# A change to a kernel

A Trainium2 kernel in Tile for eight cores. Each change is traced through the code before it is run; then its result is given, and at the end why.

## The inputs

From the reference program:

~~~python
D_MODEL = 1024
BATCH = 1
SEQ = 1024
DEPTH = 1
CHUNK = 64
HEAD_DIM = 64
M_HEADS = 4
R_HEADS = 6
W_HEADS = 6
M_WIDTH = M_HEADS * HEAD_DIM
R_WIDTH = R_HEADS * HEAD_DIM
W_WIDTH = W_HEADS * HEAD_DIM
MIX_WIDTH = M_WIDTH + R_WIDTH + W_WIDTH
CONV_WIDTH = 4
W_LORA = 64
A_LORA = 64
G_LORA = 128
D_FF = -(-8 * D_MODEL // (3 * 256)) * 256
M_COLS = 4 * M_WIDTH + 2 * M_HEADS
R_COLS = 4 * R_WIDTH
W_COLS = 3 * W_WIDTH + W_LORA + A_LORA + G_LORA
P_COLS = M_COLS + R_COLS + W_COLS
RMS_EPS = 1e-6
HEAD_LN_EPS = 1e-5
RWKV_LN_EPS = 64e-5
ROPE_BASE = 10000.0
M_INIT = -1e30
kernel_name = "hybrid_mlstm_retention_rwkv7_trunk"
_first_inputs = setup_float32
_narrow_inputs = setup_float32
~~~

The reference program's inputs, by name, type and shape, before any split over the cores:

~~~text
x: bfloat16 [1, 1024, 1024]
w_in: bfloat16 [1, 1024, 3976]
ln1_g: bfloat16 [1, 1024]
ln2_g: bfloat16 [1, 1024]
lnf_g: bfloat16 [1024]
m_conv: bfloat16 [1, 4, 512]
m_b_i: bfloat16 [1, 4]
m_b_f: bfloat16 [1, 4]
m_ln_g: bfloat16 [1, 256]
rw_mu: bfloat16 [1, 1408]
rw_w0: bfloat16 [1, 384]
rw_w_up: bfloat16 [1, 64, 384]
rw_a0: bfloat16 [1, 384]
rw_a_up: bfloat16 [1, 64, 384]
rw_g_up: bfloat16 [1, 128, 384]
rw_k_k: bfloat16 [1, 384]
rw_k_a: bfloat16 [1, 384]
rw_r_k: bfloat16 [1, 384]
rw_ln_g: bfloat16 [1, 384]
rw_ln_b: bfloat16 [1, 384]
w_out: bfloat16 [1, 1024, 1024]
w_gate: bfloat16 [1, 1024, 2816]
w_up: bfloat16 [1, 1024, 2816]
w_down: bfloat16 [1, 2816, 1024]
~~~

## The kernel

This version passes the check below. Parts that the changes do not touch are left out, as marked.

~~~python
import numpy as np
import concourse.bass as bass
from concourse import mybir
from concourse.libnrt import CoreAddress, logical_to_physical_core_id
from concourse.replica_groups import get_dma_mask_from_physical
BF = mybir.dt.bfloat16
F32 = mybir.dt.float32
ACT = mybir.ActivationFunctionType
ALU = mybir.AluOpType
AX = mybir.AxisListType
GROUPS = [list(range(8))]
CORE8 = ("core_a", "core_b", "hbm")
T = 128
MC, RC, WC = 0, 1032, 2568
NF = 11
EM05 = float(np.exp(-0.5))
def input_shard_spec():
    return {
        "w_gate": (None, None, "hbm"),
        "w_up": (None, None, "hbm"),
        "w_down": (None, "hbm", None),
    }
def _target(arm, r):
    base = arm.logical - arm.logical % 8
    dst = logical_to_physical_core_id(base + r, arm.node_id_4)
    ca = CoreAddress.from_physical(dst)
    return dict(
        pid=ca.pnc,
        routing_id=ca.rid,
        dma_engine_mask=get_dma_mask_from_physical(arm.pa.phys, dst),
    )
def _count(mask):
    return bin(mask).count("1")
def _bf(a):
    import ml_dtypes
    return np.ascontiguousarray(np.asarray(a, np.float32)).astype(ml_dtypes.bfloat16)
# ... lines 37 to 52 left out
        row = np.arange(128)[:, None]
# ... lines 54 to 64 left out
C_STR, C_INCL, C_BD, C_ROT, C_LV = 128, 640, 768, 896, 1024
C_CEN = C_LV + 7 * 64
C_SEL6 = C_CEN + 128
C_SEL2 = C_SEL6 + 384
N_CBF = C_SEL2 + 2
def _const_f32():
    s = np.arange(128)[:, None]
    t = np.arange(128)[None, :]
    mb = np.where(s <= t, 0.0, -1e30)
    hot = np.zeros((128, 4, 128))
    for h in range(4):
        hot[h, h, :] = 1.0
    return np.concatenate([mb, np.eye(128), hot.reshape(128, 512)], axis=1).astype(np.float32)
F_MB, F_ID = 0, 128
N_CF = 768
def _percore():
    theta = 1.0 / (10000.0 ** np.linspace(0.0, 1.0, 32))
    rope = np.zeros((8, 128, 4, 3, 128))
    sc = np.zeros((8, 128, 64))
    d = np.arange(128)
    th = theta[d % 32]
    tl = np.arange(128)
    for c in range(8):
        ang = (128 * c + tl)[None, :] * th[:, None]
        co, si = np.cos(ang), np.sin(ang)
        for j in range(3):
            g = 1.0 - 2.0 ** (-5.0 - (2 * j + d // 64))
            gq = g[:, None] ** (tl + 1.0)[None, :]
            gk = g[:, None] ** (-(tl + 1.0))[None, :] * 0.125
            rope[c, :, 0, j] = co * gq
            rope[c, :, 1, j] = si * gq
            rope[c, :, 2, j] = co * gk
            rope[c, :, 3, j] = si * gk
            sc[c, :, j] = g ** (-128.0 * c)
            sc[c, :, 3 + j] = g ** (128.0 * c)
        for r in range(8):
            sc[c, :, 8 + r] = 1.0 if r < c else 0.0
            for h in range(4):
                sc[c, :, 16 + r * 4 + h] = 0.0 if r < c else -1e30
    return rope.reshape(8, 128, 1536), sc.astype(np.float32)
def kernel(tc, ins, outs):
    with tc.nc.allow_non_contiguous_dma("parameter layouts"), tc.nc.allow_low_precision("bf16 operands"):
        _kernel(tc, ins, outs)
def _kernel(tc, ins, outs):
    nc = tc.nc
    V, S, G, PE, SY = nc.vector, nc.scalar, nc.gpsimd, nc.tensor, nc.sync
    POOL = mybir.EngineType.Pool
# ... lines 112 to 116 left out
    pid_v = V.partition_id()
# ... lines 118 to 120 left out
    ):
        uid = [0]
        slots, free, owner = [], {"w": [], "m": []}, {}
        stream = ["w"]
        def t_(shape, dt=BF, name=None):
            uid[0] += 1
            n = (4 if dt == F32 else 2) * int(np.prod(shape[1:]))
            pool = free[stream[0]]
            best = None
            for f in pool:
                size = slots[f]
                if best is None and n <= size <= n * (1.5 if n < 4096 else 1.2):
                    best = f
            if best is None:
                best = len(slots)
                slots.append(n)
            else:
                pool.remove(best)
            tile_ = sb.tile(shape, dt, name=name or f"t{uid[0]}", tag=f"s{best}", bufs=1)
            owner[id(tile_)] = (best, tile_, stream[0])
            return tile_
        def fr(*tiles):
            for x in tiles:
                if isinstance(x, list):
                    fr(*x)
                else:
                    best, _, st_ = owner[id(x)]
                    free[st_].append(best)
        def join():
            free["w"] += free["m"]
            free["m"] = free["w"]
            stream[0] = "w"
        def p_(shape, dt=F32):
            uid[0] += 1
            tag, n = ("ps", 6) if stream[0] == "w" else ("pm", 2)
            return psp.tile(shape, dt, name=f"p{uid[0]}", tag=tag, bufs=n)
        def mm(out, lhsT, rhs, start=True, stop=True):
            return PE.matmul(out, lhsT, rhs, start=start, stop=stop, skip_group_check=True)
        WARM1, WARM2 = 8, 20
        def warm_pe(n, after):
            pwz = p_([128, 512])
            with tc.issue_after(after.ins):
                for _ in range(n):
                    mm(pwz[:], ident, wz[:])
        agm = t_([128, 8, 338], BF, "agm")
        agr = t_([128, 8, 384], BF, "agr")
        h2all = t_([128, 2, 8, 128], BF, "h2all")
        prt = t_([128, 1024], BF, "prt")
        gat = [nc.dram_tensor(f"gat{r}", [128, 1024], BF) for r in range(1, 8)]
        order_g = (2, 4, 1, 6, 5, 3, 7)
        x_sb = t_([128, 1024])
        pid_sp = SY.partition_id()
        SY.dma_start(out=x_sb[:], in_=ins["x"][0, bass.ds(pid_sp * 128, 128), :])
        xh = t_([24, 1024])
# ... lines 175 to 181 left out
        S.dma_start(out=idt[:], in_=cbf_d[:, 0:128])
        ln1r = t_([8, 128])
        S.dma_start(out=ln1r[:], in_=ins["ln1_g"][0].rearrange("(k p) -> k p", p=128))
        wz = t_([128, 512], BF, "wz")
        G.memset(wz[:], 0.0)
        warm = t_([1, 8], F32)
        V.memset(warm[:], 1.0)
        S.activation(warm[:], warm[:], ACT.Tanh)
        ppr = t_([26, 128])
        ppl = [("rw_mu", 0, 11)] + [(nm, 11 + 3 * i, 3) for i, nm in enumerate(["rw_w0", "rw_a0", "rw_k_k", "rw_k_a", "rw_r_k"])]
        lora = t_([128, 2, 384])
# ... lines 193 to 199 left out
        gup = t_([128, 384])
        SY.dma_start(out=gup[:], in_=ins["rw_g_up"][0])
        wa = t_([128, 8, 1408], BF, "wa")
        wm = t_([128, 8, 1024], BF, "wm")
        wr = t_([128, 8, 1536], BF, "wr")
        w1v = ins["w_in"][0].rearrange("(k p) c -> p k c", p=128)
        def load_w(w, base, a, b):
            SY.dma_start(out=w[:, :, a:b], in_=w1v[:, :, base + a : base + b])
        wg8r = t_([128, 8, 8])
        SY.dma_start(out=wg8r[:], in_=w1v[:, :, 1024:1032])
        wg8 = t_([128, 8, 128], BF, "wg8")
        bif = t_([4, 2])
        SY.dma_start(out=bif[:, 0:1], in_=ins["m_b_i"][0].unsqueeze(1))
        SY.dma_start(out=bif[:, 1:2], in_=ins["m_b_f"][0].unsqueeze(1))
        ppr2 = t_([24, 128])
# ... lines 215 to 217 left out
        cf = t_([128, 256], F32)
        SY.dma_start(out=cf[:], in_=cf_d[:, 0:256])
        hot = t_([4, 4, 128], F32)
        SY.dma_start(out=hot[:], in_=cf_d[0:4, 256:768].rearrange("p (h t) -> p h t", h=4))
        sc = t_([128, 64], F32)
# ... lines 223 to 231 left out
        rope = t_([128, 4, 3, 128])
# ... lines 233 to 237 left out
        rows = t_([128, 256 + 768 + 1024])
# ... lines 239 to 241 left out
        wo = t_([128, 8, 1024], BF, "wo")
        SY.dma_start(out=wo[:], in_=ins["w_out"][0].rearrange("(k p) c -> p k c", p=128))
        wgv = ins["w_gate"][0].rearrange("(k p) c -> p k c", p=128)
        wuv = ins["w_up"][0].rearrange("(k p) c -> p k c", p=128)
        wdv = ins["w_down"][0].rearrange("(f p) c -> p f c", p=128)
        identf = cf[:, F_ID : F_ID + 128]
        mhalf = t_([128, 8], F32)
        G.memset(mhalf[:], -0.5)
        V.memset(wg8[:], 0.0)
        with tc.collective(
            replica_groups=GROUPS,
            shared_outs=[agm[:], agr[:], h2all[:], prt[:]] + [g[:, :] for g in gat],
            sems=11,
        ) as cc:
            s_m, s_r, s_h, s_p = cc.sems[:4]
            s_g = cc.sems[4:]
            def norm_scale(xt, n, rows_):
                junk = t_([rows_, n])
                ss = t_([rows_, 1], F32)
                S.activation(junk[:], xt, ACT.Square, accum_out=ss[:])
                fr(junk)
                rs = t_([rows_, 1], F32)
                V.tensor_scalar(rs[:], ss[:], 1.0 / n, 1e-6, ALU.mult, ALU.add)
                fr(ss)
                rr = t_([rows_, 1], F32)
                G.tensor_tensor(rr[:], rs[:], mhalf[0:rows_, 0:1], ALU.pow)
                fr(rs)
                return rr
            pln = p_([128, 8], BF)
            PE.transpose(pln[:], ln1r[:], ident[0:8, 0:8])
            ln1 = t_([128, 8], F32)
            V.tensor_copy(ln1[:], pln[:])
# ... lines 274 to 329 left out
            def ffn_load(parts, after):
                for dst, src, f0, f1 in parts:
                    d = SY.dma_start(out=dst[:, :, f0:f1], in_=src[:, :, f0:f1])
                    for a_ in after:
                        tc.add_manual_dep(
                            d.ins,
                            a_.ins.name,
                            mybir.DependencyInfo(mybir.DependencyClass.Sync, mybir.DependencyReason.DATA),
                        )
            def proj_cm(out, w, a, t0, t1):
                for k in range(8):
                    mm(out, w[:, k, a : a + 128], hT[:, k, t0:t1], k == 0, k == 7)
            def proj_tm(out, w, a, b):
                for k in range(8):
                    mm(out, hT[:, k, 3:131], w[:, k, a:b], k == 0, k == 7)
            def mix(ps, blk, n, out):
                for j in range(n):
                    t1 = sb.tile([128, 129], F32, tag="mixt", bufs=3)
                    S.activation(t1[:], ps[:, j, :], ACT.Copy, scale=ppf[:, blk + j : 1 + blk + j])
                    V.scalar_tensor_tensor(
                        out[:, j, :], ps[:, j, 1:129], omu[:, blk + j : blk + j + 1], t1[:, 0:128], ALU.mult, ALU.add
                    )
            def proj_w(blk, n, out):
                ps = p_([128, n, 129])
                for j in range(n):
                    proj_cm(ps[:, j, :], wa, (blk + j) * 128, 2, 131)
                mix(ps, blk, n, out)
# ... lines 357 to 436 left out
            scb = t_([128, 8])
            def diagonals(after):
                with tc.issue_after(after.ins):
                    for i in range(4):
# ... lines 441 to 523 left out
            def scores(j, q, out, mask):
                for e in range(2):
                    o = 64 * e
                    ps = p_([128, 2, 128])
                    mm(ps[:, 0, :], bn[o : o + 64, j, :], ar[o : o + 64, j, q, :])
                    mm(ps[:, 1, :], kt[o : o + 64, j, :], ar[o : o + 64, j, q, :])
                    V.tensor_tensor(
                        out[:, e, :, :], ps[:], cb[:, mask : mask + 128].unsqueeze(1).broadcast_to([128, 2, 128]), ALU.mult
                    )
            for j in range(3):
                scores(j, 0, ma[j], C_STR)
            def ab(h):
                return ma[h // 2][:, h % 2, 0, :]
            def ak(h):
                return ma[h // 2][:, h % 2, 1, :]
            def rb(h):
                return mr[h // 2][:, h % 2, 0, :]
            def rkm(h):
                return mr[h // 2][:, h % 2, 1, :]
            proj_w(6, 3, v_)
            fr(wa)
            def transp(srcs):
                ps = p_([128, len(srcs), 128], BF)
                for i, s_ in enumerate(srcs):
                    PE.transpose(ps[:, i, :], s_, ident)
                return ps
# ... lines 550 to 560 left out
            def values():
                pv = p_([128, 3, 128])
                for j in range(3):
                    mm(pv[:, j, :], v_[:, j, :], cb[:, C_CEN : C_CEN + 128])
                S.copy(vtm[:].rearrange("p h e -> p (h e)"), pv[:].rearrange("p j t -> p (j t)"))
                pt = transp([ar[:, j, 0, :] for j in range(3)])
                V.tensor_copy(rhs_[:, :, 1, :], pt[:].rearrange("p j (e d) -> p (j e) d", e=2))
                pav = p_([128, 6, 64])
                for h in range(6):
                    mm(pav[:, h, :], ak(h), vtm[:, h, :])
                S.copy(rhs_[:, :, 0, :], pav[:])
            for l in range(7):
                b = 1 << l
                n = 64 // b
                def half(tl, i, q):
                    return tl[:, i, :].rearrange("p (n two b) -> p n two b", two=2, b=b)[:, :, q, :]
                def halves(tl, q):
                    return tl[:].rearrange("p h (n two b) -> p h n two b", two=2, b=b)[:, :, :, q, :]
                msk = cb[:, C_LV + 64 * l : C_LV + 64 * (l + 1)].rearrange("p (n b) -> p n b", b=b)
# ... lines 580 to 582 left out
                for gI in range(2):
# ... lines 584 to 588 left out
                    for i in range(3):
                        mm(pP[:, i, :, :], ab(3 * gI + i), half(X, i, 0))
                    V.tensor_tensor(halves(Pt, 0), pP[:], msk.unsqueeze(1).broadcast_to([128, 3, n, b]), ALU.mult)
                    pY = p_([128, 3, n, b])
                    for i in range(3):
                        mm(pY[:, i, :, :], Pt[:, i, :], half(Y, i, 1))
                    if l < 6:
                        pX = p_([128, 3, n, b])
                        for i in range(3):
                            mm(pX[:, i, :, :], Y[:, i, :], half(Pt, i, 0))
                        V.tensor_tensor(halves(X, 0), pX[:], halves(X, 0), ALU.add)
                    S.copy(halves(Y, 1), pY[:])
            fr(Xs, Ps)
            for gI in range(2):
                pu = p_([128, 3, 128])
                for i in range(3):
                    mm(pu[:, i, :], Ys[gI][:, i, :], rhs_[:, 3 * gI + i, :, :])
                S.copy(
                    uw[:, :, 3 * gI : 3 * gI + 3, :].rearrange("p a h e -> p h a e"),
                    pu[:].rearrange("p h (a e) -> p h a e", a=2),
                )
            fr(Ys)
            btm = t_([128, 3, 128])
            ktm = t_([128, 3, 128])
            pt = transp([bh[:, j, :] for j in range(3)])
            fr(bh)
            S.copy(btm[:], pt[:])
            pt = transp([kh[:, j, :] for j in range(3)])
            fr(kh)
            S.copy(ktm[:], pt[:])
# ... lines 619 to 793 left out
            V.tensor_tensor(
                rv[:],
                prv[:].rearrange("p (h e) -> p h e", h=6),
                rvm[:].unsqueeze(2).broadcast_to([128, 6, 64]),
                ALU.add,
            )
            fr(rvm)
            prg = p_([128, 384])
            proj_tm(prg[:], wr, 1152, 1536)
            fr(wr, rope)
            tg = t_([128, 384], F32)
            S.activation(tg[:], prg[:], ACT.Tanh, scale=0.5)
            rgg2 = t_([128, 384])
            V.scalar_tensor_tensor(rgg2[:], tg[:], 1.0, prg[:], ALU.add, ALU.mult)
            fr(tg)
            rgg = t_([128, 384])
            V.tensor_scalar(rgg[:], rgg2[:], 0.5, None, ALU.mult)
            fr(rgg2)
            pse = [p_([128, 3, 128]) for _ in range(2)]
            for h in range(6):
                j, o = h // 2, 64 * (h % 2)
                mm(pse[h % 2][:, j, :], rqk[o : o + 64, 3 + j, :], rqk[o : o + 64, j, :])
            rsd = t_([128, 6, 128])
            for e in range(2):
                V.tensor_tensor(
                    rsd[:].rearrange("p (j two) t -> p j two t", two=2)[:, :, e, :],
                    pse[e][:],
                    cb[:, C_INCL : C_INCL + 128].unsqueeze(1).broadcast_to([128, 3, 128]),
                    ALU.mult,
                )
            pyr = p_([128, 6, 64])
            for h in range(6):
                mm(pyr[:, h, :], rsd[:, h, :], rv[:, h, :])
            fr(rsd)
            ryl = t_([128, 384], F32)
            S.copy(ryl[:], pyr[:].rearrange("p h e -> p (h e)"))
            pt = transp([rqk[:, 3 + j, :] for j in range(3)])
            rkt = t_([128, 3, 128])
            S.copy(rkt[:], pt[:])
            prn = p_([128, 3, 128])
            for j in range(3):
                mm(prn[:, j, :], rkt[:, j, :], rv[:, 2 * j : 2 * j + 2, :])
            fr(rv, rkt)
            for hp in range(2):
                o = 64 * hp
                V.tensor_tensor(
                    paym[o : o + 64, 130:322].rearrange("p (j e) -> p j e", j=3),
                    prn[o : o + 64, :, o : o + 64],
                    sc[o : o + 64, 0:3].unsqueeze(2).broadcast_to([64, 3, 64]),
                    ALU.mult,
                )
            stream[0] = "w"
            cc.remote_dma_broadcast_einops(agm[:], paym[:], remote_sem=s_m, repeat="R p f -> S p R f")
            fr(paym)
            cc.wait_inc(s_m, 16, acquire=[agm[:]])
            trig_m = cc.last_trigger
            cc.wait_inc(s_r, 16, acquire=[agr[:]])
            join()
            wg = t_([128, 8, 1408], BF, "wg")
            wu = t_([128, 8, 1408], BF, "wu")
            ffn_load([(wg, wgv, 0, 512), (wg, wgv, 512, 1024), (wg, wgv, 1024, 1408)], [])
            ffn_load([(wu, wuv, 0, 512), (wu, wuv, 512, 1024), (wu, wuv, 1024, 1408)], [trig_r, trig_m])
            for j in range(3):
                scores(j, 1, mr[j], C_INCL)
            pyw = p_([128, 6, 64])
            for h in range(6):
                mm(pyw[:, h, :], rb(h), uw[:, 0, h, :], True, False)
                mm(pyw[:, h, :], rkm(h), vtm[:, h, :], False, True)
            wyl = t_([128, 384], F32)
            S.copy(wyl[:], pyw[:].rearrange("p h e -> p (h e)"))
            pre = p_([128, 3, 128])
            for h in range(6):
                j, o = h // 2, 64 * (h % 2)
                mm(pre[o : o + 64, j, :], uw[:, 1, h, :], rb(h))
            fr(uw)
            reff = t_([128, 3, 128])
            V.tensor_tensor(reff[:], pre[:], ar[:, :, 1, :], ALU.add)
            rks = t_([128, 3, 2])
            G.memset(rks[:], 0.0)
# ... lines 873 to 884 left out
            S.copy(gsb[:], pgg[:])
            wgg = t_([128, 384])
            V.tensor_tensor(wgg[:], gsb[:], rows[:, 256:640], ALU.mult)
            pvu = transp([v_[:, j, :] for j in range(3)])
            bv = t_([128, 384])
            V.tensor_tensor(
                bv[:].rearrange("p (h e) -> p h e", h=6), pvu[:].rearrange("p j (e d) -> p (j e) d", e=2), bon[:].unsqueeze(2).broadcast_to([128, 6, 64]), ALU.mult
            )
            fr(bon)
            bv2 = t_([128, 384])
            V.tensor_tensor(bv2[:], bv[:], rows[:, 640:1024], ALU.add)
            fr(bv)
            wbb = t_([128, 384])
            V.tensor_tensor(wbb[:], bv2[:], gsb[:], ALU.mult)
            fr(gsb, bv2)
            ycat = t_([128, 1024], BF, "ycat")
            def head_norm(y, H, eps, mul, add, out):
                sqy = t_([128, H, 64], F32)
                S.activation(sqy[:], y.rearrange("p (h e) -> p h e", h=H), ACT.Square)
                s2 = t_([128, H], F32)
                V.tensor_reduce(s2[:], sqy[:], AX.X, ALU.add)
                fr(sqy)
                vr = t_([128, H], F32)
                V.tensor_scalar(vr[:], s2[:], 1.0 / 64, eps, ALU.mult, ALU.add)
                fr(s2)
                yg = t_([128, H * 64])
                V.tensor_tensor(yg[:], y, mul, ALU.mult)
                rs = t_([128, H], F32)
                G.tensor_tensor(rs[:], vr[:], mhalf[:, 0:H], ALU.pow)
                fr(vr)
                rsb_ = rs[:].unsqueeze(2).broadcast_to([128, H, 64])
                if add is None:
                    V.tensor_tensor(
                        out.rearrange("p (h e) -> p h e", h=H), yg[:].rearrange("p (h e) -> p h e", h=H), rsb_, ALU.mult
                    )
                else:
                    tmp = t_([128, H * 64])
                    V.tensor_tensor(
                        tmp[:].rearrange("p (h e) -> p h e", h=H), yg[:].rearrange("p (h e) -> p h e", h=H), rsb_, ALU.mult
                    )
                    V.tensor_tensor(out, tmp[:], add, ALU.add)
                    fr(tmp)
                fr(yg, rs)
            Mb = t_([128, 8, 3, 128], BF, "Mb")
            with tc.issue_after(pow0.ins):
                G.memset(Mb[:], 0.0)
            fr(rs0, rr0)
            for c0, c1 in ((1, 3), (3, 7)):
                for hp, f in ((0, V.tensor_copy), (1, S.copy)):
                    o = 64 * hp
                    f(
                        Mb[o : o + 64, c0:c1, :, o : o + 64],
                        agr[o : o + 64, c0:c1, 0:192].rearrange("p c (j k) -> p c j k", j=3),
                    )
            st = t_([128, 8, 192], BF, "st")
            G.memset(st[:, 0, :], 0.0)
            V.tensor_copy(st[:, 1, :], agr[:, 0, 192:384])
            for c in range(1, 7):
                pss = p_([128, 3, 64])
                for j in range(3):
                    mm(pss[:, j, :], Mb[:, c, j, :], st[:, c, 64 * j : 64 * j + 64])
                V.tensor_tensor(
                    st[:, c + 1, :], pss[:].rearrange("p j e -> p (j e)"), agr[:, c, 192:384], ALU.add
                )
            fr(Mb)
            wsb = t_([128, 3, 128])
            G.memset(wsb[:], 0.0)
            for hp in range(2):
                o = 64 * hp
                V.tensor_copy(
                    wsb[o : o + 64, :, o : o + 64],
                    st[o : o + 64, bass.ds(pid_v, 1), :].rearrange("p a (j e) -> p (a j) e", j=3),
                )
            fr(st)
            pyw = p_([128, 3, 128])
            for j in range(3):
                lw_ = mm(pyw[:, j, :], reff[:, j, :], wsb[:, j, :])
            fr(reff, wsb)
            warm_pe(WARM1, lw_)
            wy = t_([128, 384], F32)
            V.tensor_tensor(wy[:], pyw[:].rearrange("p j e -> p (j e)"), wyl[:], ALU.add)
            fr(wyl)
            head_norm(wy[:], 6, 64e-5, wgg[:], wbb[:], ycat[:, 640:1024])
            fr(wgg, wbb, wy)
            psr = p_([128, 192])
            for c in range(7):
                mm(psr[:], imk[:, c, :], agm[:, c, 130:322], c == 0, c == 6)
            rsb = t_([128, 3, 128])
            G.memset(rsb[:], 0.0)
            for hp in range(2):
                o = 64 * hp
                V.tensor_tensor(
                    rsb[o : o + 64, :, o : o + 64],
                    psr[o : o + 64, :].rearrange("p (j e) -> p j e", j=3),
                    sc[o : o + 64, 3:6].unsqueeze(2).broadcast_to([64, 3, 64]),
                    ALU.mult,
                )
            pyr = p_([128, 3, 128])
            for j in range(3):
                mm(pyr[:, j, :], rqk[:, j, :], rsb[:, j, :])
            fr(rqk, rsb)
            ry = t_([128, 384], F32)
            V.tensor_tensor(ry[:], pyr[:].rearrange("p j e -> p (j e)"), ryl[:], ALU.add)
            fr(ryl)
            head_norm(ry[:], 6, 1e-5, rgg[:], None, ycat[:, 256:640])
            fr(rgg, ry)
            sca = agm[:, :, 322:338].bitcast(F32)
            blm = t_([128, 4, 8], F32)
            V.tensor_tensor(
                blm[:], sca[:, :, 0:4].rearrange("p c h -> p h c"), sc[:, 8:16].unsqueeze(1).broadcast_to([128, 4, 8]), ALU.mult
            )
            rst = t_([128, 4, 8], F32)
# ... lines 997 to 1016 left out
            fr(mlc)
            V.tensor_tensor(val[:], val[:], sc[:, 16:48].rearrange("p (c h) -> p h c", h=4), ALU.add)
            mi0 = t_([128, 4], F32)
            V.tensor_reduce(mi0[:], val[:], AX.X, ALU.max)
# ... lines 1021 to 1023 left out
            wv0 = t_([128, 4, 8], F32)
            V.tensor_tensor(wv0[:], val[:], mi[:].unsqueeze(2).broadcast_to([128, 4, 8]), ALU.subtract)
            fr(val)
            wv1 = t_([128, 4, 8], F32)
            S.activation(wv1[:], wv0[:], ACT.Exp)
            fr(wv0)
            wv = t_([128, 4, 8], F32)
            V.tensor_tensor(wv[:], wv1[:], sc[:, 8:16].unsqueeze(1).broadcast_to([128, 4, 8]), ALU.mult)
            fr(wv1)
            msc = t_([128, 8, 2, 65])
            for hp in range(2):
                o = 64 * hp
                V.tensor_tensor(
                    msc[o : o + 64, :, :, :],
                    agm[o : o + 64, :, 0:130].rearrange("p c (j e) -> p c j e", j=2),
                    wv[o : o + 64, :, :]
                    .rearrange("p (j two) c -> p c j two", two=2)[:, :, :, hp]
                    .unsqueeze(3)
                    .broadcast_to([64, 8, 2, 65]),
                    ALU.mult,
                )
            fr(wv)
            psm = p_([128, 130])
            for c in range(7):
                mm(psm[:], ident, msc[:, c, :, :].rearrange("p j e -> p (j e)"), c == 0, c == 6)
            fr(msc)
            msb = t_([128, 2, 2, 65])
            G.memset(msb[:], 0.0)
            for hp in range(2):
                o = 64 * hp
                S.copy(msb[o : o + 64, :, hp, :], psm[o : o + 64, :].rearrange("p (j e) -> p j e", j=2))
            pym = p_([128, 4, 65])
            for j in range(2):
# ... lines 1057 to 1062 left out
            V.tensor_tensor(e3[:, 1, :], mi[:], big[:], ALU.subtract)
            fr(mi)
            V.scalar_tensor_tensor(e3[:, 2, :], b_tm, -1.0, big[:], ALU.mult, ALU.subtract)
            fr(gtm, big)
            x3 = t_([128, 3, 4], F32)
            lexp = S.activation(x3[:], e3[:], ACT.Exp)
            with tc.issue_after(lexp.ins):
                S.activation(warm[:], warm[:], ACT.Silu)
            fr(e3)
            be = t_([128, 4], F32)
            V.tensor_scalar(be[:], x3[:, 1, :], 1.0 / 32, None, ALU.mult)
            n1 = t_([128, 4, 65], F32)
            V.tensor_tensor(n1[:], pym[:], be[:].unsqueeze(2).broadcast_to([128, 4, 65]), ALU.mult)
            fr(be)
            n2 = t_([128, 4, 65], F32)
            V.tensor_tensor(n2[:], myl[:], x3[:, 0, :].unsqueeze(2).broadcast_to([128, 4, 65]), ALU.mult)
            fr(myl)
            n3 = t_([128, 4, 65], F32)
# ... lines 1081 to 1089 left out
            fr(dn2)
            my = t_([128, 256], F32)
            V.tensor_tensor(
                my[:].rearrange("p (h e) -> p h e", h=4),
                n3[:, :, 0:64],
                rd[:].unsqueeze(2).broadcast_to([128, 4, 64]),
                ALU.mult,
            )
            fr(n3, rd)
            head_norm(my[:], 4, 1e-5, mgg[:], None, ycat[:, 0:256])
            fr(mgg, my)
            pt = p_([128, 8, 128], BF)
            yT = t_([128, 8, 128])
            for k in range(8):
                PE.transpose(pt[:, k, :], ycat[:, k * 128 : (k + 1) * 128], ident)
            fr(ycat)
            S.copy(yT[:, 0:4, :], pt[:, 0:4, :])
            V.tensor_copy(yT[:, 4:8, :], pt[:, 4:8, :])
            x2 = t_([128, 1024], F32, "x2")
            jk2 = t_([128, 1024])
            sp2 = t_([128, 2], F32)
            for d in range(2):
                po = p_([128, 512])
                for k in range(8):
                    last = mm(po[:], yT[:, k, :], wo[:, k, d * 512 : (d + 1) * 512], k == 0, k == 7)
                V.tensor_tensor(x2[:, d * 512 : (d + 1) * 512], po[:], x_sb[:, d * 512 : (d + 1) * 512], ALU.add)
                S.activation(
                    jk2[:, d * 512 : (d + 1) * 512], x2[:, d * 512 : (d + 1) * 512], ACT.Square, accum_out=sp2[:, d : d + 1]
                )
            fr(yT, jk2)
            warm_pe(WARM2, last)
            sq2 = t_([128, 1], F32)
            V.tensor_scalar(sq2[:], sp2[:, 0:1], 1.0 / 1024, 1e-6, ALU.mult, ALU.add)
            rs2 = t_([128, 1], F32)
            V.tensor_scalar(rs2[:], sp2[:, 1:2], 1.0 / 1024, sq2[:], ALU.mult, ALU.add)
            fr(sp2, sq2)
            rr2 = t_([128, 1], F32)
            G.tensor_tensor(rr2[:], rs2[:], mhalf[:, 0:1], ALU.pow)
            fr(rs2)
            xs2 = t_([128, 1024])
            V.tensor_scalar(xs2[:, 0:640], x2[:, 0:640], rr2[:], None, ALU.mult)
            S.activation(xs2[:, 640:1024], x2[:, 640:1024], ACT.Copy, scale=rr2[:])
            fr(rr2)
            pt = p_([128, 8, 128], BF)
            for k in (0, 5, 1, 6, 2, 7, 3, 4):
                PE.transpose(pt[:, k, :], xs2[:, k * 128 : (k + 1) * 128], ident)
            fr(xs2)
            h2m = h2all[:, 0, :, :]
            V.tensor_tensor(h2m[:, 0:5, :], pt[:, 0:5, :], ppf2[:, 0:5].unsqueeze(2).broadcast_to([128, 5, 128]), ALU.mult)
            for k in range(5, 8):
                S.activation(h2m[:, k, :], pt[:, k, :], ACT.Copy, scale=ppf2[:, k : k + 1])
            fr(ppf2)
            for arm in tc.SwitchCoreId([POOL], n=128):
                t = _target(arm, (arm.logical % 8) ^ 1)
                cc.remote_dma(
                    h2all[:, 1, :, :].rearrange("p k t -> p (k t)"),
                    h2m.rearrange("p k t -> p (k t)"),
                    remote_sem=s_h,
                    **t,
# ... lines 1149 to 1155 left out
            def wdf(f, d):
                w = wd0[:, f, :] if f < 8 else wd1[:, f - 8, :]
                return w[:, d * 512 : (d + 1) * 512]
            actT = t_([128, NF, 256], BF, "actT")
            def gate_up(pf, f, r0, r1):
                for i, w in enumerate((wg, wu)):
                    for k in range(8):
                        mm(
                            pf[:, i, 128 * r0 : 128 * r1],
                            w[:, k, f * 128 : (f + 1) * 128],
                            h2all[:, r0:r1, k, :],
                            k == 0,
                            k == 7,
                        )
            EARLY = 1
# ... lines 1171 to 1173 left out
            for f in range(NF):
                if f < EARLY:
                    pf = pfs[f]
                    gate_up(pf, f, 1, 2)
                else:
                    pf = p_([128, 2, 256])
                    gate_up(pf, f, 0, 2)
                sg = sb.tile([128, 256], BF, tag="sg", bufs=2)
                S.activation(sg[:], pf[:, 0, :], ACT.Silu)
                V.tensor_tensor(actT[:, f, :], pf[:, 1, :], sg[:], ALU.mult)
            psd = t_([128, 1024], BF, "psd")
            for d in range(2):
                po = p_([128, 512])
                for f in range(NF):
                    mm(po[:], actT[:, f, 128:256], wdf(f, d), f == 0, f == NF - 1)
                S.copy(psd[:, d * 512 : (d + 1) * 512], po[:])
            for arm in tc.SwitchCoreId([POOL], n=128):
                t = _target(arm, (arm.logical % 8) ^ 1)
# ... lines 1192 to 1196 left out
            jk3 = t_([128, 1024])
            sp3 = t_([128, 3], F32)
            xg = t_([128, 1024], F32, "xg")
            gf_ = rows[:, 1024:2048]
            for d, (a, b) in enumerate(((0, 512), (512, 768), (768, 1024))):
# ... lines 1202 to 1207 left out
                V.tensor_tensor(x3f[:, a:b], po[:, 0 : b - a], x2q[:, a:b], ALU.add)
                S.activation(jk3[:, a:b], x3f[:, a:b], ACT.Square, accum_out=sp3[:, d : d + 1])
                if d == 1:
                    sq3 = t_([128, 1], F32)
                    V.tensor_scalar(sq3[:], sp3[:, 0:1], 1.0 / 1024, 1e-6, ALU.mult, ALU.add)
                    sq4 = t_([128, 1], F32)
                    V.tensor_scalar(sq4[:], sp3[:, 1:2], 1.0 / 1024, sq3[:], ALU.mult, ALU.add)
                    fr(sq3, sq4)
                if d < 2:
                    V.tensor_tensor(xg[:, a:b], x3f[:, a:b], gf_[:, a:b], ALU.mult)
            fr(x2, actT, x2q, jk3)
            rs3 = t_([128, 1], F32)
            V.tensor_scalar(rs3[:], sp3[:, 2:3], 1.0 / 1024, sq4[:], ALU.mult, ALU.add)
            fr(sp3)
            V.tensor_tensor(xg[:, a:b], x3f[:, a:b], gf_[:, a:b], ALU.mult)
            fr(x3f)
            rr3 = t_([128, 1], F32)
            G.tensor_tensor(rr3[:], rs3[:], mhalf[:, 0:1], ALU.pow)
            fr(rs3)
            of = t_([128, 1024], BF, "of")
            V.tensor_scalar(of[:, 0:640], xg[:, 0:640], rr3[:], None, ALU.mult)
            S.activation(of[:, 640:1024], xg[:, 640:1024], ACT.Copy, scale=rr3[:])
            fr(xg, rr3)
            out_v = outs[0][0].rearrange("(r p) d -> p r d", p=128)
            for arm in tc.SwitchCoreId([POOL], n=128):
                me = arm.logical % 8
                if me == 0:
                    cc.wait_entry_barrier(synchronizes=[g[:, :] for g in gat])
                    for r in order_g:
                        ph = logical_to_physical_core_id(arm.logical + r, arm.node_id_4)
                        inc = _count(get_dma_mask_from_physical(ph, arm.pa.phys))
                        cc.wait_inc(s_g[r - 1], inc, acquire=[gat[r - 1][:, :]])
                else:
                    t = _target(arm, 0)
                    cc.remote_dma(gat[me - 1][:, :], of[:], remote_sem=s_g[me - 1], **t)
            pid_all = nc.partition_id()
            with tc.If(pid_all == 0):
                SY.dma_start(out=out_v[:, 0, :], in_=of[:])
                for i, r in enumerate(order_g):
                    q = S if i % 2 else SY
                    q.dma_start(out=outs[0][0, 128 * r : 128 * (r + 1), :], in_=gat[r - 1][:, :])
            fr(of)
        fr(x_sb, xh, ln1r, warm, ppr, lora, gup, wm, wr, wg8r, wg8, bif, ppr2, cf, hot, rope, rows, wo)
~~~

## The check

Each version is built for the chip and then run in the instruction-level simulator with its race detector on. The run must end, and the outputs must be finite and agree with the reference within bounds. A version can fail by a data race, a semaphore race, a deadlock, NaN or inf, wrong values, a read of memory that it has not written, or a refusal by the build. The simulator fills memory that was never written with NaN and refuses most reads of bytes that still belong to an earlier tile. Tile gives a tile its slot at its first write; tiles of one tag take their slots in the order in which the code first writes them, while other ready work may be reordered; a deadlock over slots is found when the kernel is built. The race detector takes semaphore waits and drains, with what follows from them, as order. Queue order serves between TensorE's matmuls and transposes, except in the row-tile case below; on another engine it does not order a compute instruction's write after an earlier compute instruction's read, whatever the distance. It also counts as data races, when nothing orders them, two engines on one PSUM bank and 32-partition quadrant, reads included; two matmuls from different row tiles of one tiling mode into one bank and quadrant; and two Pool instructions in which different Q7 cores both read or both write the same 16 partitions, the cores being counted from each operand's start partition. A wait on an engine's compute instruction covers its earlier compute instructions. Most reads of SBUF or PSUM bytes last written under another tensor's name are refused, padding included.

## Change 1, to the kernel above

~~~diff
--- before.py
+++ after.py
@@ -89,8 +89,8 @@
         co, si = np.cos(ang), np.sin(ang)
         for j in range(3):
             g = 1.0 - 2.0 ** (-5.0 - (2 * j + d // 64))
-            gq = g[:, None] ** (tl + 1.0)[None, :]
-            gk = g[:, None] ** (-(tl + 1.0))[None, :] * 0.125
+            gq = g[:, None] ** (128.0 * c + tl + 1.0)[None, :]
+            gk = g[:, None] ** (-(128.0 * c + tl + 1.0))[None, :] * 0.125
             rope[c, :, 0, j] = co * gq
             rope[c, :, 1, j] = si * gq
             rope[c, :, 2, j] = co * gk
@@ -152,7 +152,7 @@
             stream[0] = "w"
         def p_(shape, dt=F32):
             uid[0] += 1
-            tag, n = ("ps", 6) if stream[0] == "w" else ("pm", 2)
+            tag, n = ("ps", 4) if stream[0] == "w" else ("pm", 2)
             return psp.tile(shape, dt, name=f"p{uid[0]}", tag=tag, bufs=n)
         def mm(out, lhsT, rhs, start=True, stop=True):
             return PE.matmul(out, lhsT, rhs, start=start, stop=stop, skip_group_check=True)
@@ -255,6 +255,18 @@
         ) as cc:
             s_m, s_r, s_h, s_p = cc.sems[:4]
             s_g = cc.sems[4:]
+            epsc = t_([128, 4], F32, "epsc")
+            for i, e in enumerate((1e-6, 64e-5, 1e-5, 4e-5)):
+                G.memset(epsc[:, i : i + 1], e)
+            def rsq(out, in_, scale, bias):
+                n_ = out.shape[-1]
+                sd = t_([out.shape[0], n_], F32)
+                S.activation(sd[:], in_, ACT.Sqrt, scale=scale, bias=bias)
+                V.reciprocal(out, sd[:])
+                fr(sd)
+            def sqrt_table(after):
+                with tc.issue_after(after.ins):
+                    S.activation(warm[:], warm[:], ACT.Sqrt)
             def norm_scale(xt, n, rows_):
                 junk = t_([rows_, n])
                 ss = t_([rows_, 1], F32)
@@ -598,7 +610,7 @@
                             mm(pX[:, i, :, :], Y[:, i, :], half(Pt, i, 0))
                         V.tensor_tensor(halves(X, 0), pX[:], halves(X, 0), ALU.add)
                     S.copy(halves(Y, 1), pY[:])
-            fr(Xs, Ps)
+            fr(rs0, rr0, Xs, Ps)
             for gI in range(2):
                 pu = p_([128, 3, 128])
                 for i in range(3):
@@ -803,12 +815,9 @@
             fr(wr, rope)
             tg = t_([128, 384], F32)
             S.activation(tg[:], prg[:], ACT.Tanh, scale=0.5)
-            rgg2 = t_([128, 384])
-            V.scalar_tensor_tensor(rgg2[:], tg[:], 1.0, prg[:], ALU.add, ALU.mult)
+            rgg = t_([128, 384])
+            V.scalar_tensor_tensor(rgg[:], tg[:], 1.0, prg[:], ALU.add, ALU.mult)
             fr(tg)
-            rgg = t_([128, 384])
-            V.tensor_scalar(rgg[:], rgg2[:], 0.5, None, ALU.mult)
-            fr(rgg2)
             pse = [p_([128, 3, 128]) for _ in range(2)]
             for h in range(6):
                 j, o = h // 2, 64 * (h % 2)
@@ -821,12 +830,11 @@
                     cb[:, C_INCL : C_INCL + 128].unsqueeze(1).broadcast_to([128, 3, 128]),
                     ALU.mult,
                 )
-            pyr = p_([128, 6, 64])
+            pyr = psp.tile([128, 6, 64], F32, name="pyr", tag="yr", bufs=1)
+            mm(pyr[:].rearrange("p h e -> p (h e)"), wz[:, 0:128], wz[:, 0:384], True, False)
             for h in range(6):
-                mm(pyr[:, h, :], rsd[:, h, :], rv[:, h, :])
+                mm(pyr[:, h, :], rsd[:, h, :], rv[:, h, :], False, False)
             fr(rsd)
-            ryl = t_([128, 384], F32)
-            S.copy(ryl[:], pyr[:].rearrange("p h e -> p (h e)"))
             pt = transp([rqk[:, 3 + j, :] for j in range(3)])
             rkt = t_([128, 3, 128])
             S.copy(rkt[:], pt[:])
@@ -836,12 +844,7 @@
             fr(rv, rkt)
             for hp in range(2):
                 o = 64 * hp
-                V.tensor_tensor(
-                    paym[o : o + 64, 130:322].rearrange("p (j e) -> p j e", j=3),
-                    prn[o : o + 64, :, o : o + 64],
-                    sc[o : o + 64, 0:3].unsqueeze(2).broadcast_to([64, 3, 64]),
-                    ALU.mult,
-                )
+                S.copy(paym[o : o + 64, 130:322].rearrange("p (j e) -> p j e", j=3), prn[o : o + 64, :, o : o + 64])
             stream[0] = "w"
             cc.remote_dma_broadcast_einops(agm[:], paym[:], remote_sem=s_m, repeat="R p f -> S p R f")
             fr(paym)
@@ -855,12 +858,11 @@
             ffn_load([(wu, wuv, 0, 512), (wu, wuv, 512, 1024), (wu, wuv, 1024, 1408)], [trig_r, trig_m])
             for j in range(3):
                 scores(j, 1, mr[j], C_INCL)
-            pyw = p_([128, 6, 64])
+            pyw = psp.tile([128, 6, 64], F32, name="pyw", tag="yw", bufs=1)
+            mm(pyw[:].rearrange("p h e -> p (h e)"), wz[:, 0:128], wz[:, 0:384], True, False)
             for h in range(6):
-                mm(pyw[:, h, :], rb(h), uw[:, 0, h, :], True, False)
-                mm(pyw[:, h, :], rkm(h), vtm[:, h, :], False, True)
-            wyl = t_([128, 384], F32)
-            S.copy(wyl[:], pyw[:].rearrange("p h e -> p (h e)"))
+                mm(pyw[:, h, :], rb(h), uw[:, 0, h, :], False, False)
+                mm(pyw[:, h, :], rkm(h), vtm[:, h, :], False, False)
             pre = p_([128, 3, 128])
             for h in range(6):
                 j, o = h // 2, 64 * (h % 2)
@@ -898,20 +900,17 @@
             V.tensor_tensor(wbb[:], bv2[:], gsb[:], ALU.mult)
             fr(gsb, bv2)
             ycat = t_([128, 1024], BF, "ycat")
-            def head_norm(y, H, eps, mul, add, out):
+            def head_norm(y, H, eps, mul, add, out, fac=1.0):
                 sqy = t_([128, H, 64], F32)
                 S.activation(sqy[:], y.rearrange("p (h e) -> p h e", h=H), ACT.Square)
                 s2 = t_([128, H], F32)
                 V.tensor_reduce(s2[:], sqy[:], AX.X, ALU.add)
                 fr(sqy)
-                vr = t_([128, H], F32)
-                V.tensor_scalar(vr[:], s2[:], 1.0 / 64, eps, ALU.mult, ALU.add)
+                rs = t_([128, H], F32)
+                rsq(rs[:], s2[:], fac / 64, epsc[:, eps : eps + 1])
                 fr(s2)
                 yg = t_([128, H * 64])
                 V.tensor_tensor(yg[:], y, mul, ALU.mult)
-                rs = t_([128, H], F32)
-                G.tensor_tensor(rs[:], vr[:], mhalf[:, 0:H], ALU.pow)
-                fr(vr)
                 rsb_ = rs[:].unsqueeze(2).broadcast_to([128, H, 64])
                 if add is None:
                     V.tensor_tensor(
@@ -924,70 +923,43 @@
                     )
                     V.tensor_tensor(out, tmp[:], add, ALU.add)
                     fr(tmp)
-                fr(yg, rs)
-            Mb = t_([128, 8, 3, 128], BF, "Mb")
-            with tc.issue_after(pow0.ins):
-                G.memset(Mb[:], 0.0)
-            fr(rs0, rr0)
-            for c0, c1 in ((1, 3), (3, 7)):
-                for hp, f in ((0, V.tensor_copy), (1, S.copy)):
-                    o = 64 * hp
-                    f(
-                        Mb[o : o + 64, c0:c1, :, o : o + 64],
-                        agr[o : o + 64, c0:c1, 0:192].rearrange("p c (j k) -> p c j k", j=3),
-                    )
+                fr(rs, yg)
             st = t_([128, 8, 192], BF, "st")
             G.memset(st[:, 0, :], 0.0)
             V.tensor_copy(st[:, 1, :], agr[:, 0, 192:384])
             for c in range(1, 7):
                 pss = p_([128, 3, 64])
-                for j in range(3):
-                    mm(pss[:, j, :], Mb[:, c, j, :], st[:, c, 64 * j : 64 * j + 64])
+                for h in range(6):
+                    o, j = 64 * (h % 2), h // 2
+                    mm(
+                        pss[o : o + 64, j, :],
+                        agr[o : o + 64, c, 64 * j : 64 * j + 64],
+                        st[o : o + 64, c, 64 * j : 64 * j + 64],
+                    )
                 V.tensor_tensor(
                     st[:, c + 1, :], pss[:].rearrange("p j e -> p (j e)"), agr[:, c, 192:384], ALU.add
                 )
-            fr(Mb)
-            wsb = t_([128, 3, 128])
-            G.memset(wsb[:], 0.0)
-            for hp in range(2):
-                o = 64 * hp
-                V.tensor_copy(
-                    wsb[o : o + 64, :, o : o + 64],
-                    st[o : o + 64, bass.ds(pid_v, 1), :].rearrange("p a (j e) -> p (a j) e", j=3),
-                )
+            wst = t_([128, 192])
+            V.tensor_copy(wst[:], st[:, bass.ds(pid_v, 1), :].rearrange("p a e -> p (a e)"))
             fr(st)
-            pyw = p_([128, 3, 128])
-            for j in range(3):
-                lw_ = mm(pyw[:, j, :], reff[:, j, :], wsb[:, j, :])
-            fr(reff, wsb)
+            for h in range(6):
+                o, j = 64 * (h % 2), h // 2
+                lw_ = mm(pyw[:, h, :], reff[o : o + 64, j, :], wst[o : o + 64, 64 * j : 64 * j + 64], False, True)
+            fr(reff, wst)
             warm_pe(WARM1, lw_)
-            wy = t_([128, 384], F32)
-            V.tensor_tensor(wy[:], pyw[:].rearrange("p j e -> p (j e)"), wyl[:], ALU.add)
-            fr(wyl)
-            head_norm(wy[:], 6, 64e-5, wgg[:], wbb[:], ycat[:, 640:1024])
-            fr(wgg, wbb, wy)
+            head_norm(pyw[:].rearrange("p h e -> p (h e)"), 6, 1, wgg[:], wbb[:], ycat[:, 640:1024])
+            fr(wgg, wbb)
             psr = p_([128, 192])
             for c in range(7):
                 mm(psr[:], imk[:, c, :], agm[:, c, 130:322], c == 0, c == 6)
-            rsb = t_([128, 3, 128])
-            G.memset(rsb[:], 0.0)
-            for hp in range(2):
-                o = 64 * hp
-                V.tensor_tensor(
-                    rsb[o : o + 64, :, o : o + 64],
-                    psr[o : o + 64, :].rearrange("p (j e) -> p j e", j=3),
-                    sc[o : o + 64, 3:6].unsqueeze(2).broadcast_to([64, 3, 64]),
-                    ALU.mult,
-                )
-            pyr = p_([128, 3, 128])
-            for j in range(3):
-                mm(pyr[:, j, :], rqk[:, j, :], rsb[:, j, :])
+            rsb = t_([128, 192])
+            S.copy(rsb[:], psr[:])
+            for h in range(6):
+                o, j = 64 * (h % 2), h // 2
+                mm(pyr[:, h, :], rqk[o : o + 64, j, :], rsb[o : o + 64, 64 * j : 64 * j + 64], False, True)
             fr(rqk, rsb)
-            ry = t_([128, 384], F32)
-            V.tensor_tensor(ry[:], pyr[:].rearrange("p j e -> p (j e)"), ryl[:], ALU.add)
-            fr(ryl)
-            head_norm(ry[:], 6, 1e-5, rgg[:], None, ycat[:, 256:640])
-            fr(rgg, ry)
+            head_norm(pyr[:].rearrange("p h e -> p (h e)"), 6, 3, rgg[:], None, ycat[:, 256:640], 4.0)
+            fr(rgg)
             sca = agm[:, :, 322:338].bitcast(F32)
             blm = t_([128, 4, 8], F32)
             V.tensor_tensor(
@@ -1030,19 +1002,20 @@
             wv = t_([128, 4, 8], F32)
             V.tensor_tensor(wv[:], wv1[:], sc[:, 8:16].unsqueeze(1).broadcast_to([128, 4, 8]), ALU.mult)
             fr(wv1)
-            msc = t_([128, 8, 2, 65])
+            wv2 = t_([128, 2, 8], F32)
             for hp in range(2):
                 o = 64 * hp
-                V.tensor_tensor(
-                    msc[o : o + 64, :, :, :],
-                    agm[o : o + 64, :, 0:130].rearrange("p c (j e) -> p c j e", j=2),
-                    wv[o : o + 64, :, :]
-                    .rearrange("p (j two) c -> p c j two", two=2)[:, :, :, hp]
-                    .unsqueeze(3)
-                    .broadcast_to([64, 8, 2, 65]),
-                    ALU.mult,
+                V.tensor_copy(
+                    wv2[o : o + 64, :, :], wv[o : o + 64, :, :].rearrange("p (j two) c -> p j two c", two=2)[:, :, hp, :]
                 )
             fr(wv)
+            msc = t_([128, 8, 2, 65])
+            for c in range(7):
+                for j in range(2):
+                    S.activation(
+                        msc[:, c, j, :], agm[:, c, 65 * j : 65 * j + 65], ACT.Copy, scale=wv2[:, j, c : c + 1]
+                    )
+            fr(wv2)
             psm = p_([128, 130])
             for c in range(7):
                 mm(psm[:], ident, msc[:, c, :, :].rearrange("p j e -> p (j e)"), c == 0, c == 6)
@@ -1066,8 +1039,7 @@
             fr(gtm, big)
             x3 = t_([128, 3, 4], F32)
             lexp = S.activation(x3[:], e3[:], ACT.Exp)
-            with tc.issue_after(lexp.ins):
-                S.activation(warm[:], warm[:], ACT.Silu)
+            sqrt_table(lexp)
             fr(e3)
             be = t_([128, 4], F32)
             V.tensor_scalar(be[:], x3[:, 1, :], 1.0 / 32, None, ALU.mult)
@@ -1096,7 +1068,7 @@
                 ALU.mult,
             )
             fr(n3, rd)
-            head_norm(my[:], 4, 1e-5, mgg[:], None, ycat[:, 0:256])
+            head_norm(my[:], 4, 2, mgg[:], None, ycat[:, 0:256])
             fr(mgg, my)
             pt = p_([128, 8, 128], BF)
             yT = t_([128, 8, 128])
@@ -1120,12 +1092,9 @@
             warm_pe(WARM2, last)
             sq2 = t_([128, 1], F32)
             V.tensor_scalar(sq2[:], sp2[:, 0:1], 1.0 / 1024, 1e-6, ALU.mult, ALU.add)
-            rs2 = t_([128, 1], F32)
-            V.tensor_scalar(rs2[:], sp2[:, 1:2], 1.0 / 1024, sq2[:], ALU.mult, ALU.add)
+            rr2 = t_([128, 1], F32)
+            rsq(rr2[:], sp2[:, 1:2], 1.0 / 1024, sq2[:])
             fr(sp2, sq2)
-            rr2 = t_([128, 1], F32)
-            G.tensor_tensor(rr2[:], rs2[:], mhalf[:, 0:1], ALU.pow)
-            fr(rs2)
             xs2 = t_([128, 1024])
             V.tensor_scalar(xs2[:, 0:640], x2[:, 0:640], rr2[:], None, ALU.mult)
             S.activation(xs2[:, 640:1024], x2[:, 640:1024], ACT.Copy, scale=rr2[:])
@@ -1137,8 +1106,10 @@
             h2m = h2all[:, 0, :, :]
             V.tensor_tensor(h2m[:, 0:5, :], pt[:, 0:5, :], ppf2[:, 0:5].unsqueeze(2).broadcast_to([128, 5, 128]), ALU.mult)
             for k in range(5, 8):
-                S.activation(h2m[:, k, :], pt[:, k, :], ACT.Copy, scale=ppf2[:, k : k + 1])
+                lh2 = S.activation(h2m[:, k, :], pt[:, k, :], ACT.Copy, scale=ppf2[:, k : k + 1])
             fr(ppf2)
+            with tc.issue_after(lh2.ins):
+                S.activation(warm[:], warm[:], ACT.Silu)
             for arm in tc.SwitchCoreId([POOL], n=128):
                 t = _target(arm, (arm.logical % 8) ^ 1)
                 cc.remote_dma(
@@ -1179,8 +1150,9 @@
                     pf = p_([128, 2, 256])
                     gate_up(pf, f, 0, 2)
                 sg = sb.tile([128, 256], BF, tag="sg", bufs=2)
-                S.activation(sg[:], pf[:, 0, :], ACT.Silu)
+                lsilu = S.activation(sg[:], pf[:, 0, :], ACT.Silu)
                 V.tensor_tensor(actT[:, f, :], pf[:, 1, :], sg[:], ALU.mult)
+            sqrt_table(lsilu)
             psd = t_([128, 1024], BF, "psd")
             for d in range(2):
                 po = p_([128, 512])
@@ -1216,14 +1188,11 @@
                 if d < 2:
                     V.tensor_tensor(xg[:, a:b], x3f[:, a:b], gf_[:, a:b], ALU.mult)
             fr(x2, actT, x2q, jk3)
-            rs3 = t_([128, 1], F32)
-            V.tensor_scalar(rs3[:], sp3[:, 2:3], 1.0 / 1024, sq4[:], ALU.mult, ALU.add)
-            fr(sp3)
             V.tensor_tensor(xg[:, a:b], x3f[:, a:b], gf_[:, a:b], ALU.mult)
             fr(x3f)
             rr3 = t_([128, 1], F32)
-            G.tensor_tensor(rr3[:], rs3[:], mhalf[:, 0:1], ALU.pow)
-            fr(rs3)
+            rsq(rr3[:], sp3[:, 2:3], 1.0 / 1024, sq4[:])
+            fr(sp3)
             of = t_([128, 1024], BF, "of")
             V.tensor_scalar(of[:, 0:640], xg[:, 0:640], rr3[:], None, ALU.mult)
             S.activation(of[:, 640:1024], xg[:, 640:1024], ACT.Copy, scale=rr3[:])
@@ -1247,4 +1216,4 @@
                     q = S if i % 2 else SY
                     q.dma_start(out=outs[0][0, 128 * r : 128 * (r + 1), :], in_=gat[r - 1][:, :])
             fr(of)
-        fr(x_sb, xh, ln1r, warm, ppr, lora, gup, wm, wr, wg8r, wg8, bif, ppr2, cf, hot, rope, rows, wo)
+        fr(x_sb, xh, ln1r, ppr, lora, gup, wm, wr, wg8r, wg8, bif, ppr2, cf, hot, rope, rows, wo)
~~~

### Trace

1. The diff, hunk by hunk.
 - `_percore`: `gq`, `gk` take exponent `128c+tl+1`.
 - `p_`: tag `ps` goes from 6 to 4 slots.
 - New `epsc` [128,4] F32, `rsq` (ACT Sqrt, then DVE reciprocal), `sqrt_table`.
 - `rs0`, `rr0` are freed earlier.
 - `rgg` loses its factor 0.5.
 - `pyr` becomes tile tag `yr`, zero-started from `wz`; `ryl` goes.
 - The `paym[130:322]` scaling becomes a copy.
 - `pyw` becomes tag `yw`, zero-started; `wyl` goes.
 - `head_norm`: `eps` becomes an index, `fac` is added.
 - `Mb`, `wsb`, the dense `rsb`, `wy`, `ry` go; 64-row matmuls on `agr`, `wst`, `rsb` replace them.
 - `msc` is built by ScalarE with `wv2`.
 - Table warm-ups move; two more pow sites become `rsq`; `warm` leaves the last `fr`.

2. Decay. Does the fold keep the algebra? Before, the k side carried `g^-(tl+1)` and the payload `sc[0:3] = g^(-128c)`; the q side carried `g^(tl+1)` and `sc[3:6] = g^(128c)`. The new tables hold those products. Local scores multiply `g^(128c+t+1)` by `g^-(128c+s+1)`, which is `g^(t-s)`. Extreme: g = 31/32, c = 7, tl = 127 gives exponent 1024, about 1.3e14 and 7.6e-15, both within bf16's exponent range. The paym copy needs no scale any more. Closed.

3. PSUM space. Tags: `ps` 4, `pm` 2, `yr` 1, `yw` 1, total 8 banks. `pyr` and `pyw` are 6·64·4 = 1536 bytes, inside a 2048-byte bank. Does 4 starve the `ps` tag? In the level loop each group's `pP` is read before its `pY` and `pX` are written; `values` has `pv`, `pt`, `pav`; the tail holds `pym` through few allocations. In stream `m` the two `pse` tiles are read by the `rsd` products before `transp` needs a slot. No printed place holds four while a fifth's write must precede their release. Places left out cannot be counted.

4. Zero start. `mm(pyr[:].rearrange("p h e -> p (h e)"), wz[:, 0:128], wz[:, 0:384], True, False)`: `wz` was set by `G.memset(wz[:], 0.0)`, so 384 columns on 128 partitions receive 0 with their bits set. The PSUM page of the Trainium skill says a start clears the bank's bits over the written quadrants and a later write without it adds where the bit is set. So h = 0, 3 and 5 all add onto 0 or onto the earlier partial. Each of the two tags is used once, and no other group starts in those banks. Values close.

5. State chain. `mm(pss[o : o + 64, j, :], agr[o : o + 64, c, ...], st[o : o + 64, c, ...])`, each with start. h = 0: rows 0-63, output partitions 0-63. h = 1: rows 64-127, output partitions 64-127. Do two row tiles meet in one bank and quadrant? The bank is shared, but the quadrants are {0,1} against {2,3}. h = 2 returns to the first row tile and its own quadrants, at j = 1. No pair from different row tiles shares a quadrant. A later start on the same quadrants clears bits but not data, and each product is a single matmul, so nothing is lost. c runs 1 to 6 and `st[:, 7, :]` is the last write; `st[:, 0, :]` is the memset and `st[:, 1, :]` a copy, so `pid_v` 0 to 7 reads written bytes. Closed.

6. Retention and RWKV finals. For h = 0 to 5:
 `lw_ = mm(pyw[:, h, :], reff[o : o + 64, j, :], wst[o : o + 64, 64 * j : 64 * j + 64], False, True)`.
 h = 0: o = 0, K = 64, rows 0-63, stationary columns 128, output partitions 0-127, columns 0-63 of the `yw` bank.
 h = 1: o = 64, K = 64, rows 64-127, output partitions 0-127, columns 64-127 of the same bank.
 h = 2 to 5 alternate o = 0, 64, 0, 64.
 Question: what orders h = 0 against h = 1? The two are 64-row tiles of one tiling mode, at row positions 0 and 64, and both write all four quadrants of one bank. The columns are disjoint, but bank and quadrant decide. TensorE queue order does not serve across row tiles of one tiling mode in one bank and quadrant. The PSUM page of the Trainium skill reports that two TensorE writes from different row tiles of one mode into one bank and quadrant raise the collision error, or give silently wrong sums at small widths.
 Does Tile insert a wait? Both are TensorE instructions on one tile, and such a pair gets queue order only; separate PSUM tiles per row tile would make it safe. No `issue_after` stands between them, and that would be a NoSync edge anyway. No reader on another engine comes between h = 0 and h = 1: the first reader of `pyw` is the Square in `head_norm`, after h = 5. So the pair is unordered on every schedule.

7. The same pattern follows in `mm(pyr[:, h, :], rqk[o : o + 64, j, :], rsb[o : o + 64, ...], False, True)`, in the `yr` bank. The contrast is in the surviving code: `mm(pse[h % 2][:, j, :], rqk[o : o + 64, 3 + j, :], rqk[o : o + 64, j, :])` gives each row half its own tile, and `scores` takes a new `ps` for each `e`. The removed lines used block-diagonal `wsb` and the dense `rsb` with K = 128, a single row position. The removal of the block-diagonal zeros is what brought in the two row tiles.

8. `head_norm` on PSUM. ScalarE Square and VectorE `yg` read one bank. Tile serializes two engines on one bank of a tensor. `V.tensor_tensor(yg[:], y, mul, ...)` has one PSUM input, the other in SBUF: legal. Closed.

9. Scale arithmetic. `rgg` is doubled; `fac = 4.0` and `epsc[3] = 4e-5` give rs = 1/(2·sqrt(var + 1e-5)), which cancels it. Indices 1 and 2 are 64e-5 and 1e-5, as before. `epsc` is written in all four columns before use. In `rsq`, `sq2` holds the first half plus 1e-6 and is the bias for the second half; `sq4` likewise. Closed.

10. `msc`. c = 0 to 6 is written, c = 7 is not, and `psm` reads c in range(7). `wv2[0:64]` takes even heads and `wv2[64:128]` odd heads, as the old product did. The scale operand is a [128,1] F32 column. Closed.

11. `warm`. Its values stay positive: tanh(1), then Sqrt, Silu, Sqrt. No NaN.

12. Early `fr(rs0, rr0)`. The lines that write and last read these, and `pow0`, are left out, so nothing is settled there. The `Mb` memset and its `issue_after` leave together, along with all printed readers of `Mb`.

13. Weighing. Operands look legal, the banks add to eight, and the values agree. The earlier free and the smaller `ps` tag are only possible trouble in lines not printed. The row-tile pairs of step 6, first h = 0 with h = 1 on `pyw`, then those on `pyr`, are certain on any schedule and reached before any comparison of outputs. The forecast is a data race: a PSUM conflict between TensorE row tiles.

Verdict before the run: it fails with a data race (chance of passing: 5 in 100).

### Result

The version failed with a data race.

~~~text
concourse.bass_interp.WorkerRaceCondition: Worker process crashed during simulation: 1 (exit code 1), 2 (exit code 1), 3 (exit code 1), 4 (exit code 1), 5 (exit code 1), 6 (exit code 1), 7 (exit code 1), 8 (exit code 1)
Worker 1 raised bass_rust.PsumBankConflict: PSUM bank conflict (core 0): PE WRITE(pyw_1181) and the earlier PE WRITE(pyw_1181) both use PSUM bank 7, partitions 0-31, and nothing orders them: the earlier instruction is PE instruction #1057 and engine PE is only synchronized with PE instructions through #1055. PSUM collision: two Tensor Engine matmuls from different row tiles (stationary operands at SBUF partitions 0 and 64, tiling mode 64x128) write the same PSUM bank quadrant (partitions 0-127 and 0-127) without ordering. The PE array runs different row tiles of one tiling mode concurrently; o [cut]
Prior Instruction I-1284 :  PE Matmult wait:S[DVE_88]>=176 out=[dt.float32@pyw_1181_set:[[384, 128], [1, 64]]] in=[dt.bfloat16@t272_1282_set:[[192, 64], [1, 64]], dt.bfloat16@t253_1202_set:[[384, 64], [1, 128]]] start_tensor_calc=False stop_tensor_calc=True tile_size=(64, 128) tile_position=(0, 0) ldweights=False  layer=timed_kernel
Current Instruction I-1285 :  PE Matmult out=[dt.float32@pyw_1181_set+64:[[384, 128], [1, 64]]] in=[dt.bfloat16@t272_1282_set+12288:[[192, 64], [1, 64]], dt.bfloat16@t253_1202_set+24576:[[384, 64], [1, 128]]] start_tensor_calc=False stop_tensor_calc=True tile_size=(64, 128) tile_position=(64, 0) ldweights=False  layer=timed_kernel
Prior Instruction Traceback:
File "kernel.py", line 107, in kernel
_kernel(tc, ins, outs)
File "kernel.py", line 947, in _kernel
lw_ = mm(pyw[:, h, :], reff[o : o + 64, j, :], wst[o : o + 64, 64 * j : 64 * j + 64], False, True)
File "kernel.py", line 158, in mm
return PE.matmul(out, lhsT, rhs, s
~~~

## Trying a fix

Step 6 found it: I-1284 and I-1285 are h = 0 and h = 1 of the `pyw` final, tile positions (0, 0) and (64, 0), bank 7. The message is cut. Block-diagonal 128-row operands supply one row tile; step 7's `pyr` pair needs the same.

~~~diff
--- before.py
+++ after.py
@@ -940,10 +940,15 @@
                     st[:, c + 1, :], pss[:].rearrange("p j e -> p (j e)"), agr[:, c, 192:384], ALU.add
                 )
-            wst = t_([128, 192])
-            V.tensor_copy(wst[:], st[:, bass.ds(pid_v, 1), :].rearrange("p a e -> p (a e)"))
+            wst = t_([128, 3, 128])
+            G.memset(wst[:], 0.0)
+            for hp in range(2):
+                o = 64 * hp
+                V.tensor_copy(
+                    wst[o : o + 64, :, o : o + 64],
+                    st[o : o + 64, bass.ds(pid_v, 1), :].rearrange("p a (j e) -> p (a j) e", j=3),
+                )
             fr(st)
-            for h in range(6):
-                o, j = 64 * (h % 2), h // 2
-                lw_ = mm(pyw[:, h, :], reff[o : o + 64, j, :], wst[o : o + 64, 64 * j : 64 * j + 64], False, True)
+            for j in range(3):
+                lw_ = mm(pyw[:, 2 * j : 2 * j + 2, :].rearrange("p h e -> p (h e)"), reff[:, j, :], wst[:, j, :], False, True)
             fr(reff, wst)
             warm_pe(WARM1, lw_)
@@ -953,9 +958,11 @@
             for c in range(7):
                 mm(psr[:], imk[:, c, :], agm[:, c, 130:322], c == 0, c == 6)
-            rsb = t_([128, 192])
-            S.copy(rsb[:], psr[:])
-            for h in range(6):
-                o, j = 64 * (h % 2), h // 2
-                mm(pyr[:, h, :], rqk[o : o + 64, j, :], rsb[o : o + 64, 64 * j : 64 * j + 64], False, True)
+            rsb = t_([128, 3, 128])
+            G.memset(rsb[:], 0.0)
+            for hp in range(2):
+                o = 64 * hp
+                S.copy(rsb[o : o + 64, :, o : o + 64], psr[o : o + 64, :].rearrange("p (j e) -> p j e", j=3))
+            for j in range(3):
+                mm(pyr[:, 2 * j : 2 * j + 2, :].rearrange("p h e -> p (h e)"), rqk[:, j, :], rsb[:, j, :], False, True)
             fr(rqk, rsb)
             head_norm(pyr[:].rearrange("p h e -> p (h e)"), 6, 3, rgg[:], None, ycat[:, 256:640], 4.0)
~~~

Both finals now use K = 128 at row position 0, so queue order serves between them and the earlier partial sums. Pair j fills heads 2j and 2j+1; the zero blocks add nothing across heads. `wst` and `rsb` grow from 384 to 768 bytes per partition, less than `Mb` gave back, and PSUM stays at eight banks. Faults hidden after this point, such as the four `ps` slots or the new table code, remain the main risk. Chance of passing: 84 in 100.

The patched version passed the check.

The run confirms that the 128-row form clears both pairs and that nothing hidden behind the race fails the check; the patched version was not run on a chip. It cures the fault and adds no wait between the matmuls. It gives up the 64-row halves in the two finals, with their zero blocks back, and keeps accumulation onto the local sums. Another way is one PSUM tile per row half, as `pse` has, but the tags already take all eight banks, so another tag would have to give some up.

## Why change 1 failed

The rule comes from the check's text and the Trainium skill's PSUM page: queue order does not serve between two row tiles of one tiling mode, and bank and quadrant count, not columns. Before the change, the zero-padded `wsb` and `rsb` let each final contract all 128 partitions from one row position.

The hazard is real on the chip: that page reports measured error 1004 for such writes at four or more fp32 columns per matmul, and these have 64. This kernel was not run on a chip.

The trace in hindsight. The forecast was right, and step 6 decided it; step 5 separated the harmless `pss` case by quadrants. One word is wrong in steps 1 and 7: the old `rsb` was not dense but zero-padded and block-diagonal like `wsb`, as its `G.memset(rsb[:], 0.0)` shows; the conclusion does not depend on it. Step 7's `pyr` pair has the same form, though the printed message names only the `pyw` pair; the patched version lacks both. The patched version keeps the state chain of step 5, the zero start, four `ps` slots and the earlier `fr(rs0, rr0)`, so those doubts close in the simulator. Steps 3 and 12 rested partly on left-out lines.

To carry over. When a block-diagonal K = 128 matmul is split into 64-row halves, check whether halves at partitions 0 and 64, which are different row tiles, write a shared PSUM bank and quadrant with no wait between them; disjoint columns do not separate them, disjoint output quadrants do.
